# A change to a kernel

A Trainium2 kernel in raw Bass. Each change is traced through the code before it is run; then its result is given, and at the end why.

## The inputs

From the reference program:

~~~python
D_MODEL = 2048
BATCH = 1
SEQ = 128
DEPTH = 1
DEC_BATCH = 1
DEC_SEQ = 128
PAST_LEN = 128
GRID_W = 64
NORM_EPS = 1e-6
M_HEADS = 4
M_QK = 128
M_V = 256
M_CHUNK = 64
M_QK_W = M_HEADS * M_QK
M_V_W = M_HEADS * M_V
M_GATES = 4 * M_HEADS
A_HEADS = 16
A_KV = 4
A_GROUP = A_HEADS // A_KV
A_HD = 64
A_Q_W = A_HEADS * A_HD
A_KV_W = A_KV * A_HD
WINDOW = 128
ROPE_THETA = 10000.0
D_FF = 5632
N_MOD = 9
IN_SIZES = (M_QK_W, M_QK_W, M_V_W, M_V_W, M_GATES, A_Q_W, A_KV_W, A_KV_W, D_MODEL, D_MODEL)
IN_COLS = 2 * M_QK_W + 2 * M_V_W + M_GATES + A_Q_W + 2 * A_KV_W + 2 * D_MODEL
kernel_name = 'hybrid_mlstm_swa_flow_step'
~~~

The reference program's inputs, by name, type and shape:

~~~text
x_prompt: float32 [1, 128, 2048]
x_sample: float32 [1, 128, 2048]
cache_attn_k: float32 [1, 1, 128, 4, 64]
cache_attn_v: float32 [1, 1, 128, 4, 64]
state_mlstm_C: float32 [1, 1, 2, 4, 256, 128]
state_mlstm_n: float32 [1, 1, 2, 4, 128]
state_mlstm_m: float32 [1, 1, 2, 4]
c: float32 [1, 2048]
c_ctx: float32 [2048]
ada_w: float32 [1, 2048, 18432]
ada_b: float32 [1, 18432]
norm_ffn1_w: float32 [1, 2048]
ffn1_wi: float32 [1, 2048, 11264]
ffn1_wo: float32 [1, 5632, 2048]
norm_mix_w: float32 [1, 2048]
w_in: float32 [1, 2048, 8720]
mlstm_gate_b: float32 [1, 16]
mlstm_norm_w: float32 [1, 1024]
attn_q_norm_w: float32 [1, 64]
attn_k_norm_w: float32 [1, 64]
attn_sink: float32 [1, 16]
w_proj_m: float32 [1, 1024, 2048]
w_proj_a: float32 [1, 1024, 2048]
w_out: float32 [1, 2048, 2048]
norm_ffn2_w: float32 [1, 2048]
ffn2_wi: float32 [1, 2048, 11264]
ffn2_wo: float32 [1, 5632, 2048]
~~~

## The kernel

This version passes the check below. Parts that the changes do not touch are left out, as marked.

~~~python
from contextlib import ExitStack
import numpy as np
import concourse.bass as bass
from concourse import mybir
F32 = mybir.dt.float32
F32R = mybir.dt.float32r
ALU = mybir.AluOpType
ACT = mybir.ActivationFunctionType
AX = mybir.AxisListType
P = 128
D = 2048
KD = D // P
GROUPS = 2
CTX, LAT = 0, 1
TOK = GROUPS * P
CH = 512
NCH = D // CH
D_FF = 5632
FCH = D_FF // CH
MH, MQK, MV = 4, 128, 256
AH, AKV, HD = 16, 4, 64
NMOD = 9
EPS = 1e-6
GRID_W = 64
NEG = -3.0e38
IN_GATES = 2 * MH * MQK + 2 * MH * MV
VW = MV + 1
ZQ, ZK, ZV = 0, MH * MQK, 2 * MH * MQK
ZO = ZV + MH * VW
ZAQ = ZO + MH * MV
ZAK = ZAQ + AH * HD
ZAV = ZAK + AKV * HD
ZW = ZAV + AKV * HD
ZCH = (ZW - MH) // CH
NG = 4 * MH
# ... lines 36 to 45 left out
Z_ORDER = (0, 1, 2, 3, 6, 7, 8, 4, 5)
RAW, SPL = 4, 4
SH1, SC1, G1, SH2, SC2, G2, SH3, SC3, G3 = range(NMOD)
ADA_PRE = 8
PRE_CHUNKS = [v * 4 + q for q in range(4) for v in (SC1, SH1)] + [4 * G1]
QT = 6
C_ID, C_TRI, C_MASK, C_COS, C_SIN, C_SEL, C_TWO = 0, 128, 384, 640, 704, 768, 800
# ... lines 53 to 76 left out
        self.eng, self.sem, self.n = eng, sem, 0
    def __call__(self, *instructions):
        for ins in instructions:
# ... lines 80 to 82 left out
def build(nc, I, O):
    ctx = ExitStack()
    with ctx:
        def sem(name):
            return ctx.enter_context(nc.semaphore(name))
        def sems(name, n):
            return [sem(f"{name}{i}") for i in range(n)]
        BASE = (nc.sbuf_base + 63) // 64 * 64
        top = [BASE]
        def place(name, shape, dt=F32, at=None):
            if at is not None:
                top[0] = at
            size = 4 * int(np.prod(shape[1:]))
            t = nc.alloc_sbuf_tensor_at(name, shape, dt, offset=top[0])
            top[0] += (size + 31) // 32 * 32
            assert top[0] <= 229344, (name, top[0])
            return t
        x = place("x", [P, GROUPS, D])
# ... lines 101 to 106 stand in the diff
        adacols = place("adacols", [P, NMOD * KD, GROUPS])
        ctile = place("ctile", [P, KD, 32])
        normw = place("normw", [P, 3, KD])
# ... lines 110 to 116 left out
        SLOT = top[0]
        acc = place("acc", [P, GROUPS, D])
# ... lines 119 to 121 left out
        hT_hi = place("hT_hi", [P, 4, TOK], F32R)
        hT_lo = place("hT_lo", [P, 4, TOK], F32R)
        xm = place("xm", [P, KD, TOK], at=AFTER_ACC)
        Z = place("Z", [P, GROUPS, ZW], at=SLOT)
        SCR = top[0]
# ... lines 127 to 133 stand in the diff
        AFTER_ROWS = top[0]
        wg_raw = place("wg_raw", [P, KD, NG])
        wg = place("wg", [P, KD, 2, NG], F32R)
        AFTER_WG = top[0]
        gT = place("gT", [2 * NG, TOK], at=AFTER_ROWS)
        top[0] = AFTER_WG
        gateb = place("gateb", [P, NG])
        END = top[0]
        cache_k = place("cache_k", [P, AKV * HD])
        cache_v = place("cache_v", [P, AKV * HD])
        MN = top[0]
        m_normw = place("m_normw", [P, MH * MV])
        head_tmp = place("head_tmp", [P, AH, HD], at=MN)
        qk_w = place("qk_w", [P, 2, HD])
# ... lines 148 to 163 left out
        stat = place("stat", [P, 3, 2 * (AH + AKV)])
# ... lines 165 to 176 left out
        k_dup = place("k_dup", [P, 3, AKV, 2, HD], at=SCR)
        kTz_ctx = place("kTz_ctx", [P, AKV, 2, P])
        prob = place("prob", [P, 2, CH])
        kTz_lat = place("kTz_lat", [P, AKV, 2, 2 * P], at=SCR + 16480)
# ... lines 181 to 187 stand in the diff
        sga0 = Z[:, LAT, 0:GROUPS * CH].rearrange("p (g c) -> p g c", g=GROUPS)
        mix = place("mix", [P, GROUPS, D], at=SLOT + 16384)
        n_new = place("n_new", [2, MH * P], at=SCR + 16480 + 8256)
        ps = nc.alloc_psum_tensor("ps", [P, 8, CH], F32)
        gate_dram = nc.dram_tensor("gate_dram", (3, KD, GROUPS, P), F32).ap()
        ident = cst[:, C_ID:C_ID + P]
# ... lines 194 to 203 left out
        bias_zeroed, xm_act, acol_ready = sem("bias_zeroed"), sem("xm_act"), sem("acol_ready")
# ... lines 205 to 208 left out
        silu_done, h_done, hT_ps, hT_hi_ready, hT_lo_ready, acc_done = (
# ... lines 210 to 215 left out
        z_copied, misc_landed, mnorm_landed = sem("z_copied"), sem("misc_landed"), sem("mnorm_landed")
# ... lines 217 to 228 left out
            sem("v_wk_ready"), sem("state_ps"), sem("state_copied"), sem("state_copied_act"))
        h_var, h_root, hm_ready = sem("h_var"), sem("h_root"), sem("hm_ready")
# ... lines 231 to 236 stand in the diff
        score_ps, neg_max_ready, prob_ready, probT_ps, probT_ready, pv_done, sink_exp, ha_ready = (
            sem("score_ps"), sem("neg_max_ready"), sem("prob_ready"), sem("probT_ps"), sem("probT_ready"),
            sem("pv_done"), sem("sink_exp"), sem("ha_ready"))
        hcT_ps, hcT_hi_ready, hcT_lo_ready = sem("hcT_ps"), sem("hcT_hi_ready"), sem("hcT_lo_ready")
        sgm_ready, sga_ready, gm_used, ga_used, mix_ready = (
            sem("sgm_ready"), sem("sga_ready"), sem("gm_used"), sem("ga_used"), sem("mix_ready"))
        mixT_ps, mixT_hi_ready, mixT_lo_ready = sem("mixT_ps"), sem("mixT_hi_ready"), sem("mixT_lo_ready")
        state_stored, kv_stored, sink_arg = sem("state_stored"), sem("kv_stored"), sem("sink_arg")
# ... lines 245 to 251 left out
        def _(sp):
            def ada_load(n, tiles=range(4)):
                c = PRE_CHUNKS[n]
                if 0 in tiles:
                    at_least(sp, ada_rows_done, n - 1)
                    src = I["ada_b"][0:1, c * CH:(c + 1) * CH].broadcast_to([GROUPS, CH])
                    sp.dma_start(ada_bias[0:GROUPS, n % 2, :], src).then_inc(bias_landed[n % 2], 16)
                for q in tiles:
                    w = I["ada_w"][0].rearrange("(q k p) n -> q p k n", k=4, p=P)[q]
                    at_least(sp, ada_used, 4 * n + q - 3)
                    sp.dma_start(ada_w_sb[:, q, :, :], w[:, :, c * CH:(c + 1) * CH]).then_inc(ada_landed[q], 16)
# ... lines 263 to 267 left out
            def ffn(f, t0):
# ... lines 269 to 273 left out
                def ffn_out(j, ts, tx):
                    src = wo[0].rearrange("(q k p) n -> p q k n", k=4, p=P)
# ... lines 276 to 333 left out
        def _(pool):
# ... lines 335 to 371 left out
            pool.dma_start(O["new_mlstm_m"][0, 0:1, 0, :], mt[P - 1:P, 0, 0:MH]).then_inc(state_stored, 16)
            pool.dma_start(O["new_mlstm_m"][0, 0:1, 1, :], mt[0:1, 1, 0:MH]).then_inc(state_stored, 16)
# ... lines 374 to 378 left out
            pool.dma_start(O["new_mlstm_n"][0, 0].rearrange("d h k -> d (h k)"), n_new[:]).then_inc(state_stored, 16)
            pool.wait_ge(h_squared, GROUPS * MH)
            pool.memset(kTz_ctx[:], 0.0).then_inc(kT_zeroed, 1)
            pool.wait_ge(state_stored, 80)
            pool.memset(kTz_lat[:], 0.0).then_inc(kT_zeroed, 1)
# ... lines 384 to 397 stand in the diff
                z = Z[:, LAT, ZAQ + h0 * HD:ZAQ + h1 * HD].rearrange("p (h d) -> p h d", d=HD)
                z4, t4 = (t.rearrange("p h (a x f) -> p h a x f", a=2, x=2) for t in (z, head_tmp[:, 0:n, :]))
                for half in range(2):
                    for xx in range(2):
                        chain(pool.tensor_tensor(t4[:, :, half, xx, :], z4[:, :, half, 1 - xx, :],
                                                 sin[:, half, xx, :].unsqueeze(1).to_broadcast([P, n, HD // 4]), ALU.mult))
                chain(pool.tensor_tensor(z, z, cst[:, C_COS:C_COS + HD].unsqueeze(1).to_broadcast([P, n, HD]), ALU.mult))
                ins = pool.tensor_tensor(z, z, head_tmp[:, 0:n, :], ALU.add)
# ... lines 406 to 418 stand in the diff
            pool.memset(ada_bias[:], 0.0).then_inc(bias_zeroed, 1)
            pool.wait_ge(units_done, U_OUT)
            pool.wait_ge(gate_stored, 32)
            gate_load(1)
            pool.wait_ge(gate_rows_ready, FCH + 1)
            gate_store(2, 0)
            pool.wait_ge(gate_stored, 48)
            pool.wait_ge(ada_used, 4 * NMOD * NCH)
            pool.wait_ge(x_updated, 2 * NCH)
            gate_load(2)
        @blk.tensor
        def _(pe):
# ... lines 431 to 448 left out
            def ada_T(c):
                pe.wait_ge(ada_blk_ready, c + 1)
                pe.transpose(ps[:, 7, P:2 * P], ada_rows_sb[:, 0:P], ident).then_inc(ada_T_done, 1)
            def norm(s):
# ... lines 453 to 459 stand in the diff
                        if g == LAT:
# ... lines 461 to 475 left out
            def unit(us, ux, hi, lo, kb, banks, first, last, halves=(0, 1), groups=(CTX, LAT)):
                pe.wait_ge(lo_ready, us + ux + 1)
                slot = us % SPL
                for kk in halves:
                    for g in groups:
                        a_hi = hi[:, kb + kk, g * P:(g + 1) * P]
                        a_lo = lo[:, kb + kk, g * P:(g + 1) * P]
                        out = ps[:, banks + g, :]
                        pe.matmul(out, a_hi, w_hi[:, slot, kk, :], start=(first and kk == 0), stop=False)
                        pe.matmul(out, a_hi, w_lo[:, slot, kk, :], start=False, stop=False)
                        mm = pe.matmul(out, a_lo, w_hi[:, slot, kk, :], start=False, stop=(last and kk == 1))
                if 1 in halves and LAT in groups:
                    mm.then_inc(units_done, 1)
                return mm
# ... lines 490 to 516 left out
            def ffn(f, u0, stage):
                def ffn_in(i, us, ux, ada=None):
# ... lines 519 to 543 left out
                    if not first:
                        pe.wait_ge(silu_done, FCH * f + i)
                    x_chunk(us, ux, 0, g_between, stage if first else None)
                    if not first:
                        pe.wait_ge(h_done, FCH * f + i)
                        pe.wait_ge(acc_done, 45 * f + 4 * i - 3)
# ... lines 550 to 558 stand in the diff
                            else:
                                pe.wait_ge(h_done, FCH * f + j + 2)
# ... lines 561 to 566 stand in the diff
                    if epilogue:
# ... lines 568 to 574 stand in the diff
                    pe.wait_ge(h_done, FCH * f + i + 1)
                    if not isinstance(i, int) or i:
# ... lines 577 to 581 left out
                    mm.then_inc(hT_ps, 1)
# ... lines 583 to 818 left out
            def new_norm():
                pe.wait_ge(inter_added, 8)
                for hd in range(MH):
                    mm = pe.matmul(ps[0:2, 4, hd * P:(hd + 1) * P], wk[:, hd, :], Z[:, CTX, ZK + hd * MQK:ZK + (hd + 1) * MQK],
                                   start=True, stop=True)
# ... lines 824 to 840 stand in the diff
                for kv in range(AKV):
                    mm = pe.transpose(ps[:, (4, 5, 0)[n], kv * P:(kv + 1) * P],
                                      k_dup[:, n, kv, :, :].rearrange("p a d -> p (a d)"), ident)
# ... lines 844 to 879 left out
            def attention(i):
                if i < 12:
                    scores(i)
                if 1 <= i <= 12:
                    prob_transposes(i - 1)
                if i >= 2:
                    values(i - 2)
# ... lines 887 to 906 left out
            for b in range(64):
# ... lines 908 to 943 left out
                if b == 15:
# ... lines 945 to 970 stand in the diff
                pe.wait_ge(sga_ready, n)
                x_chunk(U_MERGE + 8, ux, 2)
                pe.wait_ge(gm_used, n)
                for k in range(4):
                    unit(U_MERGE + 16 + k, ux, hcT_hi, hcT_lo, 2 * k, 4, k == 0, k == 3)
                pe.wait_ge(mix_ready, n)
                for k in range(4):
# ... lines 978 to 985 stand in the diff
                for k in range(8 if n < NCH - 1 else 4):
# ... lines 987 to 997 left out
        def _(act):
            chain = Chain(act, act_chain)
# ... lines 1000 to 1008 left out
            def ada_load(c, par, tiles=range(4)):
                src = I["ada_b"][0:1, bass.ds(c * CH, CH)].broadcast_to([GROUPS, CH])
                if 0 in tiles:
                    at_least(act, ada_rows_done, c - 1)
                    act.dma_start(ada_bias[0:GROUPS, par, :], src).then_inc(bias_landed[par], 16)
                for q in tiles:
                    w = I["ada_w"][0].rearrange("(q k p) n -> q p k n", k=4, p=P)[q]
                    at_least(act, ada_used, 4 * c + q - 3)
                    act.dma_start(ada_w_sb[:, q, :, :], w[:, :, bass.ds(c * CH, CH)]).then_inc(ada_landed[q], 16)
# ... lines 1018 to 1030 left out
            def norm0_quarter(q):
# ... lines 1032 to 1038 left out
                for b in range(2):
                    for g in range(GROUPS):
                        k = 4 * q + 2 + b
                        ins = act.activation(xm[:, k, g * P:(g + 1) * P], xm[:, k, g * P:(g + 1) * P], ACT.Identity,
# ... lines 1043 to 1047 left out
            def norm(s, sh, u0):
                base = 4 + 8 * (s - 1)
                def modulate(j, g):
                    act.wait_ge(norm_ps, norm_done(s, g, j))
                    for b in range(2):
                        k = 2 * j + b
                        ins = act.activation(xm[:, k, g * P:(g + 1) * P], ps[:, j, b * TOK + g * P:b * TOK + (g + 1) * P],
# ... lines 1055 to 1080 left out
                hi(7, 8)
            def ffn(f, u0):
# ... lines 1083 to 1088 stand in the diff
                        if not isinstance(i, int) or k or i:
                            split(us + k + AHEAD, ux)
# ... lines 1091 to 1098 stand in the diff
                            ada_load(ada + 2, 0, range(2) if last else range(4))
                        if k == 7:
                            act.wait_ge(units_done, us + ux + 8)
                            if not first:
                                act.wait_ge(h_done, FCH * f + i)
# ... lines 1104 to 1132 left out
                else:
                    ffn_in(0, u0, 0, g3={0: 4 * G3, 8: 4 * G3 + 1})
                    step(1, 0, g3={0: 4 * G3 + 2, 8: 4 * G3 + 3})
                with act.Fori(2, FCH - 1) as i:
                    step(i, (i - 1) * 24)
# ... lines 1138 to 1144 stand in the diff
                    root_table()
                    for n in range(2):
# ... lines 1147 to 1163 left out
            for n, name in enumerate(("c_ctx", "c", "norm_ffn1_w", "norm_mix_w", "norm_ffn2_w")):
                src = I[name].rearrange("(k p) -> k p", p=P) if len(I[name].shape) == 1 else \
# ... lines 1166 to 1192 left out
            def evict(n):
                c, banks = Z_ORDER[n], (0, 2, 0, 2, 6, 6, 6, 4, 6)[n]
                act.wait_ge(units_done, U_IN + 8 * n + 8)
                src = ps[:, banks:banks + 2, :]
                if c in (2, 3):
                    o = ZV + 2 * (c - 2) * VW
                    dst = Z[:, :, o:o + 2 * VW].rearrange("p g (h v) -> p g h v", h=2)[:, :, :, 0:MV]
                    src = src.rearrange("p g (h v) -> p g h v", h=2)
# ... lines 1201 to 1222 left out
            def decays_of(i):
# ... lines 1224 to 1226 left out
                for hd in range(MH):
                    ins = act.activation(decays[:, i % 2, hd, :], ps[:, 4 + i % 2, hd * P:(hd + 1) * P], ACT.Exp,
# ... lines 1229 to 1236 left out
            def exps(i):
                act.wait_ge(neg_max_ready, i + 1)
                at_least(act, probT_ps, i - 1)
                heads, keys = (4, P) if i < 4 else (2, 2 * P)
                for c in range(heads):
                    col = 4 * i + c if i < 4 else AH + 2 * (i - 4) + c
                    ins = act.activation(prob[:, i % 2, c * keys:(c + 1) * keys], ps[:, i % 2, c * keys:(c + 1) * keys],
                                         ACT.Exp, bias=neg_max[:, col:col + 1], accum_out=row_sum[:, col:col + 1])
                ins.then_inc(prob_ready, 1)
            def sink_exps(g):
                act.wait_ge(sink_arg, g + 1)
                act.activation(stat[:, 1, 0:AH], stat[:, 0, 0:AH], ACT.Exp).then_inc(sink_exp, 1)
# ... lines 1249 to 1252 left out
            for b in range(64):
# ... lines 1254 to 1266 left out
                if b == 15:
                    act.wait_ge(inter_added, 8)
                    for n in range(2):
                        act.wait_ge(state_ps, n + 1)
                        act.copy(c_new[:, 0, 4 * n:4 * n + 4, :].rearrange("p a k -> p (a k)"), ps[:, 2 + n, :]).then_inc(state_copied_act, 1)
                if b in (17, 18):
                    act.wait_ge(den_ready, 1)
                    for c in range(4 * (b - 17), 4 * (b - 17) + 4):
                        act.activation(num[:, c, 0:MV], num[:, c, 0:MV], ACT.Copy, scale=den[:, c:c + 1]).then_inc(fw_ready, 1)
                if b in (20, 21):
                    for c in range(4 * (b - 20), 4 * (b - 20) + 4):
                        g, o = c // MH, ZV + (c % MH) * VW
                        act.wait_ge(h_summed, c + 1)
                        act.activation(num[:, c, 0:MV], Z[:, g, o:o + MV], ACT.Square, accum_out=hstat[:, 0, c:c + 1]).then_inc(h_squared, 1)
                if b == 24:
                    act.wait_ge(h_var, 1)
                    act.activation(hstat[:, 2, :], hstat[:, 1, :], ACT.Sqrt).then_inc(h_root, 1)
# ... lines 1284 to 1300 stand in the diff
                    evict(4 + b // 8)
                if b == 47:
                    act.wait_ge(units_done, U_MERGE + 8)
                    act.activation(sgm[:], ps[:, 6:8, :], ACT.Sigmoid).then_inc(sgm_ready, 1)
                if b == 55:
                    act.wait_ge(units_done, U_MERGE + 16)
                    act.activation(sga0, ps[:, 6:8, :], ACT.Sigmoid).then_inc(sga_ready, 1)
            def blocks_hi(hi, src_ps, done):
                for j in range(8):
                    act.wait_ge(src_ps, j + 1)
                    act.copy(hi[:, 2 * j:2 * j + 2, :].rearrange("p a t -> p (a t)"), ps[:, j, :]).then_inc(done, 1)
            def merge(n, ux):
                for k in range(24):
                    split(U_MERGE + k + AHEAD, ux)
                    if k == 7:
                        act.wait_ge(units_done, U_MERGE + 8 + ux)
                        act.wait_ge(mix_ready, n)
                        act.activation(sgm[:], ps[:, 0:2, :], ACT.Sigmoid).then_inc(sgm_ready, 1)
                    if k == 15:
                        act.wait_ge(units_done, U_MERGE + 16 + ux)
                        act.activation(sga[:], ps[:, 2:4, :], ACT.Sigmoid).then_inc(sga_ready, 1)
            with act.Fori(1, NCH) as n:
                merge(n, n * 24)
# ... lines 1324 to 1329 stand in the diff
                    for g in range(GROUPS):
                        sumsq(2, n, g)
# ... lines 1332 to 1340 left out
        def _(dve):
            chain = Chain(dve, dve_chain)
# ... lines 1343 to 1361 left out
            def ada_cols(c):
                dve.wait_ge(ada_T_done, c + 1)
                at = PRE_CHUNKS[c] if isinstance(c, int) and c < ADA_PRE else c
# ... lines 1365 to 1387 left out
            def norm0_quarter(q):
# ... lines 1389 to 1395 left out
                for b in range(2):
                    for g in range(GROUPS):
                        k = 4 * q + b
                        ins = dve.tensor_scalar(xm[:, k, g * P:(g + 1) * P], xm[:, k, g * P:(g + 1) * P],
# ... lines 1400 to 1408 left out
            def norm(s, sh, u0):
                def modulate(j, g):
                    dve.wait_ge(norm_ps, norm_done(s, g, j))
                    for b in range(2):
                        k = 2 * j + b
                        ins = dve.tensor_scalar(xm[:, k, g * P:(g + 1) * P], ps[:, j, b * TOK + g * P:b * TOK + (g + 1) * P],
# ... lines 1415 to 1433 left out
                modulate(6, LAT)
                lows(4, 5)
                split(u0 + 3, 0)
# ... lines 1437 to 1446 stand in the diff
                        ada_rows(c, c % 2, 16 * (c // 2 + 1))
                    if v >= 7 and m == 2:
# ... lines 1449 to 1481 left out
                def ffn_out(j, us, ux, between=None):
                    for k in range(8):
                        split(us + k + AHEAD, ux)
                        if k % 2:
                            n = k // 2
                            c = slice(n * CH, (n + 1) * CH)
                            banks = 4 if n % 2 == 0 else 2
                            dve.wait_ge(units_done, us + ux + k + 1)
                            dve.wait_ge(acc_done, 45 * f + 4 * j + n + 1)
                            dve.tensor_tensor(acc[:, :, c], acc[:, :, c], ps[:, banks:banks + 2, :], ALU.add).then_inc(acc_done, 1)
                            if between:
                                between(n)
                def ffn_end(us):
                    done = 45 * f + 4 * (FCH - 1) + 1
                    cols = [slice(n * CH, (n + 1) * CH) for n in range(NCH)]
                    def gated(n):
                        c = cols[n]
# ... lines 1499 to 1512 stand in the diff
                        else:
                            chain(ins)
                        chain(dve.tensor_tensor(acc[:, g, c], acc[:, g, c], gate_bc[:, g, c], ALU.mult))
                        dve.scalar_tensor_tensor(x[:, g, c], acc[:, g, c], 0.5, x[:, g, c], ALU.mult, ALU.add).then_inc(
                            x_updated if g == LAT else x_ctx, 1)
                    def fourth_gated(g):
                        return dve.tensor_tensor(acc[:, g, cols[3]], ps[:, 6 + g, :], gate_bc[:, g, cols[3]], ALU.mult)
                    def fourth_added(g):
# ... lines 1521 to 1527 stand in the diff
                    chain(gated(3))
# ... lines 1529 to 1751 left out
            def gated_head(c):
                g, o, v = c // MH, (c % MH) * MV, ZV + (c % MH) * VW
                zh = Z[:, g, v:v + MV]
                dve.wait_ge(zo_ready, 1)
                return dve.scalar_tensor_tensor(zh, zh, hstat[:, 3, c:c + 1], Z[:, g, ZO + o:ZO + o + MV], ALU.mult, ALU.mult)
            def key_columns(n):
                dst, o = ((kTz_ctx, 0), (kTz_lat, 0), (kTz_lat, P))[n]
                dve.wait_ge(kT_zeroed, 2)
                dve.wait_ge(atT_ps, 5 + n)
                for a in range(2):
                    r = slice(64 * a, 64 * a + 64)
                    ins = dve.tensor_copy(dst[r, :, a, o:o + P], ps[r, (4, 5, 0)[n], :].rearrange("p (k s) -> p k s", k=AKV))
                ins.then_inc(kT_copied, 1)
            def maxima(i):
                heads = 4 if i < 4 else 2
                col = 4 * i if i < 4 else AH + 2 * (i - 4)
                mx = neg_max[:, col:col + heads]
                dve.wait_ge(score_ps, i + 1)
                chain(dve.tensor_reduce(mx, ps[:, i % 2, :].rearrange("p (h s) -> p h s", h=heads), AX.X, ALU.max))
                chain(dve.tensor_tensor(mx, mx, sink[:, col % AH:col % AH + heads], ALU.max))
                dve.tensor_scalar(mx, mx, -1.0, None, ALU.mult).then_inc(neg_max_ready, 1)
            def probT_copy(i):
                dve.wait_ge(probT_ps, i + 1)
                at_least(dve, pv_done, i - 1)
                dve.tensor_copy(probT[:, i % 2, :], ps[:, 2 + i % 2, :]).then_inc(probT_ready, 1)
            def sink_args(g):
                dve.wait_ge(neg_max_ready, (4, 12)[g])
                dve.tensor_tensor(stat[:, 0, 0:AH], sink[:], neg_max[:, AH * g:AH * (g + 1)], ALU.add).then_inc(sink_arg, 1)
            def normalised(g):
# ... lines 1781 to 1784 left out
                dve.tensor_tensor(Z[:, g, ZAQ:ZAK].rearrange("p (h d) -> p h d", d=HD),
                                  ps[:, 4:6, :].rearrange("p a (h d) -> p (a h) d", d=HD),
                                  stat[:, 2, 0:AH].unsqueeze(2).to_broadcast([P, AH, HD]), ALU.mult).then_inc(ha_ready, 1)
            def mixed_lo(j):
                dve.wait_ge(hcT_hi_ready, j + 1)
                dve.tensor_tensor(hcT_lo[:, 2 * j:2 * j + 2, :].rearrange("p a t -> p (a t)"),
                                  ps[:, (0, 1, 2, 3, 2, 3, 0, 1)[j], :],
# ... lines 1792 to 1800 stand in the diff
                    dve.wait_ge(ada_used, 4 * 4 * G3)
                    dve.tensor_copy(CT[:, :, MV:MV + 1].rearrange("p n a -> p (n a)"), ps[:, 4, 40:40 + 2 * MH]).then_inc(CT_copied, 1)
# ... lines 1803 to 1832 left out
                if b in (21, 22):
                    dve.wait_ge(z_copied, 6)
                    head_squares(b - 21, 0, AH)
                if b == 23:
                    dve.wait_ge(h_squared, GROUPS * MH)
                    dve.tensor_scalar(hstat[:, 1, :], hstat[:, 0, :], 1.0 / MV, EPS, ALU.mult, ALU.add).then_inc(h_var, 1)
                if b == 24:
                    dve.wait_ge(z_copied, 7)
                    for g in range(GROUPS):
                        head_squares(g, AH, AKV)
                    dve.tensor_scalar(stat[:, 0, :], stat[:, 0, :], 1.0 / HD, EPS, ALU.mult, ALU.add).then_inc(qk_var, 1)
# ... lines 1844 to 1875 stand in the diff
                    dve.wait_ge(kv_stored, 32)
                if b == 59:
                    dve.wait_ge(units_done, U_MERGE + 20)
                    dve.wait_ge(sgm_ready, 1)
                    dve.tensor_tensor(sgm[:], sgm[:], ps[:, 4:6, :], ALU.mult).then_inc(gm_used, 1)
                if b == 63:
                    dve.wait_ge(units_done, U_MERGE + 24)
                    dve.wait_ge(sga_ready, 1)
                    dve.tensor_tensor(sga0, sga0, ps[:, 6:8, :], ALU.mult).then_inc(ga_used, 1)
                    dve.wait_ge(ga_used, 1)
                    dve.tensor_tensor(mix[:, :, 0:CH], sgm[:], sga0, ALU.add).then_inc(mix_ready, 1)
# ... lines 1887 to 1938 left out
def kernel(**inputs):
# ... lines 1940 to 1942 left out
    arrays, I, O = {}, {}, {}
    for name in INPUTS + ["consts"]:
        a = np.ascontiguousarray(shape_constants() if name == "consts" else inputs[name])
        arrays[f"in_{name}"] = a
        I[name] = nc.dram_tensor(f"in_{name}", a.shape, F32, kind="ExternalInput").ap()
    for name, shape in OUTPUTS:
        O[name] = nc.dram_tensor(f"out_{name}", shape, F32, kind="ExternalOutput").ap()
# ... lines 1950 to 1952 left out
~~~

## The check

Each version is built for the chip and then run in the instruction-level simulator with its race detector on. The run must end, and the outputs must be finite and agree with the reference within bounds. A version can fail by a data race, a semaphore race, a deadlock, NaN or inf, wrong values, a read of memory that it has not written, or a refusal by the build. The simulator fills memory that was never written with NaN and refuses most reads of bytes that still belong to an earlier tile.

## Change 1, to the kernel above

~~~diff
--- before.py
+++ after.py
@@ -101,6 +101,7 @@
         xT_hi = place("xT_hi", [P, KD, TOK], F32R)
         xT_lo = place("xT_lo", [P, KD, TOK], F32R)
         raw_w = place("raw_w", [P, RAW, 4, CH])
+        W_AT = top[0]
         w_hi = place("w_hi", [P, SPL, 2, CH], F32R)
         w_lo = place("w_lo", [P, SPL, 2, CH], F32R)
         cst = place("cst", [P, C_W])
@@ -127,7 +128,7 @@
         ada_w_sb = place("ada_w_sb", [P, 4, 4, CH])
         AFTER_ADA = top[0]
         gate_bc = place("gate_bc", [P, GROUPS, D], at=SCR + 16384)
-        y_tmp = place("y_tmp", [P, GROUPS, CH], at=SCR)
+        y_tmp = place("y_tmp", [P, GROUPS, CH], at=SCR + 32768 + 4096)
         top[0] = AFTER_ADA
         ada_bias = place("ada_bias", [P, 2, CH])
         ada_rows_sb = place("ada_rows_sb", [P, CH])
@@ -181,7 +182,7 @@
         qT = place("qT", [P, GROUPS, AH // 2, P], at=SCR + 16480 + 8256 + 2048)
         probT = place("probT", [P, 2, CH])
         assert top[0] <= END
-        hcT_hi = place("hcT_hi", [P, KD, TOK], F32R, at=SCR)
+        hcT_hi = place("hcT_hi", [P, KD, TOK], F32R, at=SCR + (W_AT - SCR) % 256)
         hcT_lo = place("hcT_lo", [P, KD, TOK], F32R)
         sgm = place("sgm", [P, GROUPS, CH], at=SLOT)
         sga = place("sga", [P, GROUPS, CH])
@@ -231,6 +232,7 @@
         ones_ready, zo_ready, qk_rinv, pool_chain, den_ready, fw_ready, h_summed, h_squared = (
             sem("ones_ready"), sem("zo_ready"), sem("qk_rinv"), sem("pool_chain"), sem("den_ready"), sem("fw_ready"),
             sem("h_summed"), sem("h_squared"))
+        ctx_scaled = sem("ctx_scaled")
         kT_zeroed, qk_var, qk_root, rope_done, k_dup_ready = (
             sem("kT_zeroed"), sem("qk_var"), sem("qk_root"), sem("rope_done"), sem("k_dup_ready"))
         atT_ps, qT_copied, kT_copied = sem("atT_ps"), sem("qT_copied"), sem("kT_copied")
@@ -384,14 +386,10 @@
             chain = Chain(pool, pool_chain)
             HN = AH + AKV
             pool.wait_ge(qk_rinv, 1)
-            for g in range(GROUPS):
-                z = Z[:, g, ZAQ:ZAV].rearrange("p (h d) -> p h d", d=HD)
-                chain(pool.tensor_tensor(z, z, stat[:, 2, HN * g:HN * (g + 1)].unsqueeze(2).to_broadcast([P, HN, HD]), ALU.mult))
-                for n, (h0, h1) in enumerate(((0, AH), (AH, HN))):
-                    ins = pool.tensor_tensor(z[:, h0:h1], z[:, h0:h1], qk_w[:, n:n + 1, :].to_broadcast([P, h1 - h0, HD]), ALU.mult)
-                    chain(ins)
-            pool.dma_start(O["new_attn_k"][0, 0].rearrange("s k d -> s (k d)"), Z[:, CTX, ZAK:ZAV]).then_inc(kv_stored, 16)
-            pool.dma_start(O["new_attn_v"][0, 0].rearrange("s k d -> s (k d)"), Z[:, CTX, ZAV:ZW]).then_inc(kv_stored, 16)
+            zl = Z[:, LAT, ZAQ:ZAV].rearrange("p (h d) -> p h d", d=HD)
+            chain(pool.tensor_tensor(zl, zl, stat[:, 2, HN:2 * HN].unsqueeze(2).to_broadcast([P, HN, HD]), ALU.mult))
+            for n, (h0, h1) in enumerate(((0, AH), (AH, HN))):
+                chain(pool.tensor_tensor(zl[:, h0:h1], zl[:, h0:h1], qk_w[:, n:n + 1, :].to_broadcast([P, h1 - h0, HD]), ALU.mult))
             sin = cst[:, C_SIN:C_SIN + HD].rearrange("p (a x f) -> p a x f", a=2, x=2)
             for h0, h1 in ((0, AH), (AH, HN)):
                 n = h1 - h0
@@ -406,13 +404,16 @@
                 if h0 == 0:
                     chain(ins)
             ins.then_inc(rope_done, 1)
+            pool.wait_ge(ctx_scaled, 3)
+            pool.dma_start(O["new_attn_k"][0, 0].rearrange("s k d -> s (k d)"), Z[:, CTX, ZAK:ZAV]).then_inc(kv_stored, 16)
+            pool.dma_start(O["new_attn_v"][0, 0].rearrange("s k d -> s (k d)"), Z[:, CTX, ZAV:ZW]).then_inc(kv_stored, 16)
             pool.wait_ge(rope_done, 1)
             pool.dma_start(m_normw[:], all_rows(I["mlstm_norm_w"], MH * MV)).then_inc(mnorm_landed, 16)
             pool.wait_ge(mnorm_landed, 16)
-            pool.wait_ge(z_copied, ZCH)
-            for g in range(GROUPS):
-                zo = Z[:, g, ZO:ZO + MH * MV]
-                ins = pool.tensor_tensor(zo, zo, m_normw[:], ALU.mult)
+            for c in range(2):
+                pool.wait_ge(z_copied, ZCH - 1 + c)
+                zo = Z[:, :, ZO + c * CH:ZO + (c + 1) * CH]
+                ins = pool.tensor_tensor(zo, zo, m_normw[:, c * CH:(c + 1) * CH].unsqueeze(1).to_broadcast([P, GROUPS, CH]), ALU.mult)
             ins.then_inc(zo_ready, 1)
             pool.wait_ge(mix_ready, NCH)
             pool.memset(acc[:], 0.0).then_inc(acc_done, 1)
@@ -453,7 +454,7 @@
                 for g in range(GROUPS):
                     pe.wait_ge(diag_ready, 2 * s + g + 1)
                     for j in range(8):
-                        if s == 1 and g == 0 and j in (1, 7):
+                        if s == 1 and g == 0 and j in (5, 7):
                             pe.wait_ge(acc_done, 44 + j // 7)
                         if s == 2 and g == 0 and j == 3:
                             pe.wait_ge(y_read, 1)
@@ -550,9 +551,9 @@
                     x_chunk(us + 8, ux, 2, u_between)
                 def ffn_out(j, us, ux, epilogue=False, between=None):
                     for n in range(2 if epilogue else NCH):
-                        banks = 4 if n % 2 == 0 else 2
+                        banks = 2 * n if epilogue else (4 if n % 2 == 0 else 2)
                         if n == 0:
-                            pe.wait_ge(hT_lo_ready, FCH * f + j + 1)
+                            pe.wait_ge(hT_lo_ready, (FCH + 1) * f + j + 1)
                         elif n == 1:
                             if epilogue:
                                 pe.wait_ge(acc_done, 45 * f + 4 * j + 1)
@@ -561,6 +562,8 @@
                         else:
                             pe.wait_ge(acc_done, 45 * f + 4 * j + n)
                         for k in range(2):
+                            if n == 0 and k == 1 and epilogue:
+                                pe.wait_ge(hT_lo_ready, (FCH + 1) * f + j + 2)
                             unit(us + 2 * n + k, ux, hT_hi, hT_lo, 2 * k, banks, k == 0, k == 1)
                         if between:
                             between(n)
@@ -568,7 +571,7 @@
                         for g in range(GROUPS):
                             for n in range(2, NCH):
                                 for k in range(2):
-                                    mm = unit(us + 2 * n + k, ux, hT_hi, hT_lo, 2 * k, (0, 6)[n - 2], k == 0, k == 1, groups=(g,))
+                                    mm = unit(us + 2 * n + k, ux, hT_hi, hT_lo, 2 * k, 2 * n, k == 0, k == 1, groups=(g,))
                                 if g == CTX:
                                     mm.then_inc(ctx_done, 1)
                 def h_transposes(i):
@@ -824,17 +827,19 @@
                 mm.then_inc(state_ps, 1)
             def attn_T(n):
                 if n == 0:
-                    pe.wait_ge(rope_done, 1)
+                    pe.wait_ge(ctx_scaled, 3)
                     pe.wait_ge(state_copied, 3)
                     pe.wait_ge(state_copied_act, 2)
                 g = n // 2
+                if n == 2:
+                    pe.wait_ge(rope_done, 1)
                 for j in range(4):
                     o = ZAQ + (4 * (n % 2) + j) * P
                     mm = pe.transpose(ps[:, n, j * P:(j + 1) * P], Z[:, g, o:o + P], ident)
                 mm.then_inc(atT_ps, 1)
             def keys_T(n):
-                pe.wait_ge(k_dup_ready, n + 1)
                 if n == 0:
+                    pe.wait_ge(k_dup_ready, 3)
                     pe.wait_ge(z_copied, 8)
                 if n == 2:
                     pe.wait_ge(qT_copied, 1)
@@ -945,26 +950,18 @@
                     new_state(2)
                     new_state(3)
                     new_norm()
-                if b == 36:
+                if b == 37:
                     for n in range(4):
                         attn_T(n)
-                if b == 37:
+                if b == 38:
                     for n in range(3):
                         keys_T(n)
-                if 39 <= b <= 52:
-                    attention(b - 39)
-                if b in (53, 54, 56, 57):
-                    j = 2 * (53, 54, 56, 57).index(b)
+                if 40 <= b <= 53:
+                    attention(b - 40)
+                if b in (54, 55, 57, 58):
+                    j = 2 * (54, 55, 57, 58).index(b)
                     mixed_T(j)
                     mixed_T(j + 1)
-            def blocks_T(at, done):
-                for j in range(8):
-                    if j == 6:
-                        pe.wait_ge(sgm_ready, 1)
-                    for b in range(2):
-                        for g in range(GROUPS):
-                            mm = pe.transpose(ps[:, j, b * TOK + g * P:b * TOK + (g + 1) * P], at(g, 2 * j + b), ident)
-                    mm.then_inc(done, 1)
             def merge(n, ux):
                 pe.wait_ge(sgm_ready, n)
                 x_chunk(U_MERGE, ux, 0)
@@ -978,8 +975,19 @@
                     unit(U_MERGE + 20 + k, ux, hcT_hi, hcT_lo, 8 + 2 * k, 6, k == 0, k == 3)
             with pe.Fori(1, NCH) as n:
                 merge(n, n * 24)
-            pe.wait_ge(mix_ready, NCH)
-            blocks_T(lambda g, k: mix[:, g, k * P:(k + 1) * P], mixT_ps)
+            for j in range(8):
+                if j == 0:
+                    pe.wait_ge(mix_ready, NCH - 1)
+                    pe.wait_ge(sga_ready, NCH)
+                if j == 4:
+                    pe.wait_ge(gm_used, NCH)
+                if j == 6:
+                    pe.wait_ge(mix_ready, NCH)
+                for b in range(2):
+                    for g in range(GROUPS):
+                        k = 2 * j + b
+                        mm = pe.transpose(ps[:, j, b * TOK + g * P:b * TOK + (g + 1) * P], mix[:, g, k * P:(k + 1) * P], ident)
+                mm.then_inc(mixT_ps, 1)
             for n in range(NCH):
                 if n >= 2:
                     pe.wait_ge(x_updated, NCH + n - 1)
@@ -1083,6 +1091,10 @@
                 def hT_hi_of(i):
                     act.wait_ge(hT_ps, FCH * f + i + 1)
                     act.copy(hT_hi[:].rearrange("p (a b) t -> p a (b t)", a=2), ps[:, 4:6, :]).then_inc(hT_hi_ready, 1)
+                def hT_hi_last():
+                    act.wait_ge(hT_ps, FCH * (f + 1))
+                    for a in range(2):
+                        act.copy(hT_hi[:, 2 * a:2 * a + 2, :].rearrange("p b t -> p (b t)"), ps[:, 4 + a, :]).then_inc(hT_hi_ready, 1)
                 def ffn_in(i, us, ux, ada=None, last=False, g3=None):
                     first = isinstance(i, int) and i == 0
                     for k in range(16):
@@ -1091,8 +1103,7 @@
                         if not first and k == (2 if isinstance(i, int) else 0):
                             hT_hi_of(i - 1)
                         if g3 is not None and k in g3:
-                            act.wait_ge(bias_zeroed, 2)
-                            ada_load(g3[k], g3[k] % 2)
+                            ada_load(g3[k], g3[k] % 2, range(2, 4) if g3[k] == 4 * G3 else range(4))
                         if ada is not None and k == 2:
                             ada_load(ada + 1, 1)
                         if ada is not None and k == 14:
@@ -1138,7 +1149,7 @@
                 step(FCH - 1, (FCH - 2) * 24, True)
                 for k in range(5):
                     if k == 0:
-                        hT_hi_of(FCH - 1)
+                        hT_hi_last()
                         act.wait_ge(h_done, FCH * f + FCH)
                     split(u0 + 16 + 24 * (FCH - 1) + k + AHEAD, 0)
                 if f == 0:
@@ -1284,17 +1295,17 @@
                 if b == 25:
                     act.wait_ge(qk_var, 1)
                     act.activation(stat[:, 1, :], stat[:, 0, :], ACT.Sqrt).then_inc(qk_root, 1)
-                if b == 37:
+                if b == 38:
                     for n in range(4):
                         act.wait_ge(atT_ps, n + 1)
                         act.copy(qT[:, n // 2, 4 * (n % 2):4 * (n % 2) + 4, :].rearrange("p a t -> p (a t)"),
                                  ps[:, n, :]).then_inc(qT_copied, 1)
-                if 40 <= b <= 51:
-                    exps(b - 40)
-                if b in (44, 51):
-                    sink_exps(b // 51)
-                if b in (54, 55, 57, 58):
-                    j = 2 * (54, 55, 57, 58).index(b)
+                if 41 <= b <= 52:
+                    exps(b - 41)
+                if b in (45, 52):
+                    sink_exps(b // 52)
+                if b in (55, 56, 58, 59):
+                    j = 2 * (55, 56, 58, 59).index(b)
                     mixed_hi(j)
                     mixed_hi(j + 1)
                 if b % 8 == 7 and b < 40:
@@ -1324,6 +1335,9 @@
             blocks_hi(xT_hi, mixT_ps, mixT_hi_ready)
             for k in range(8 * NCH - 3):
                 split(U_OUT + k + AHEAD, 0)
+                if k == 6:
+                    act.wait_ge(bias_zeroed, 2)
+                    ada_load(4 * G3, 0, range(2))
                 if k % 8 == 4 and k > 8:
                     n = k // 8 - 1
                     act.wait_ge(x_updated, NCH + n + 1)
@@ -1437,10 +1451,16 @@
                 lows(6, 7)
             def ffn(f, u0):
                 def hT_lo_of(i):
-                    dve.wait_ge(hT_hi_ready, FCH * f + i + 1)
+                    dve.wait_ge(hT_hi_ready, (FCH + 1) * f + i + 1)
                     dve.tensor_tensor(hT_lo[:].rearrange("p (a b) t -> p a (b t)", a=2), ps[:, 4:6, :],
                                       hT_hi[:].bitcast(F32).rearrange("p (a b) t -> p a (b t)", a=2),
                                       ALU.subtract).then_inc(hT_lo_ready, 1)
+                def hT_lo_last():
+                    for a in range(2):
+                        dve.wait_ge(hT_hi_ready, (FCH + 1) * f + FCH + a)
+                        dve.tensor_tensor(hT_lo[:, 2 * a:2 * a + 2, :].rearrange("p b t -> p (b t)"), ps[:, 4 + a, :],
+                                          hT_hi[:, 2 * a:2 * a + 2, :].bitcast(F32).rearrange("p b t -> p (b t)"),
+                                          ALU.subtract).then_inc(hT_lo_ready, 1)
                 def g3_step(v):
                     c, m = 4 * G3 + (v - 7) // 8, (v - 7) % 8
                     if v >= 7 and m == 0:
@@ -1499,14 +1519,14 @@
                         chain(dve.tensor_tensor(acc[:, :, c], acc[:, :, c], gate_bc[:, :, c], ALU.mult))
                         return dve.scalar_tensor_tensor(x[:, :, c], acc[:, :, c], 0.5, x[:, :, c], ALU.mult, ALU.add)
                     def both(n):
-                        c, banks = cols[n], (4, 2)[n]
+                        c, banks = cols[n], 2 * n
                         dve.wait_ge(units_done, us + 2 * n + 2)
                         dve.tensor_tensor(acc[:, :, c], acc[:, :, c], ps[:, banks:banks + 2, :], ALU.add).then_inc(acc_done, 1)
                         dve.wait_ge(acc_done, done + n + 1)
                         gated(n).then_inc(x_updated, 1)
                     def third(g):
                         c = cols[2]
-                        ins = dve.tensor_tensor(acc[:, g, c], acc[:, g, c], ps[:, g, :], ALU.add)
+                        ins = dve.tensor_tensor(acc[:, g, c], acc[:, g, c], ps[:, 4 + g, :], ALU.add)
                         if g == LAT:
                             ins.then_inc(acc_done, 1)
                             dve.wait_ge(acc_done, done + 3)
@@ -1521,7 +1541,7 @@
                         c = cols[3]
                         dve.scalar_tensor_tensor(x[:, g, c], acc[:, g, c], 0.5, x[:, g, c], ALU.mult, ALU.add).then_inc(
                             x_updated if g == LAT else x_ctx, 1)
-                    hT_lo_of(FCH - 1)
+                    hT_lo_last()
                     split(us + 3, 0)
                     dve.wait_ge(gate_landed, 32 * (2 * f + 1))
                     dve.wait_ge(acc_done, done)
@@ -1792,9 +1812,11 @@
                                   hcT_hi[:, 2 * j:2 * j + 2, :].bitcast(F32).rearrange("p a t -> p (a t)"),
                                   ALU.subtract).then_inc(hcT_lo_ready, 1)
             for b in range(64):
-                if 40 <= b <= 51:
-                    maxima(b - 40)
-                if b == 45:
+                if b in (39, 40):
+                    key_columns(2 * (b - 39))
+                if 41 <= b <= 52:
+                    maxima(b - 41)
+                if b == 46:
                     normalised(CTX)
                 split(U_B + b + AHEAD, 0)
                 if b == 0:
@@ -1844,32 +1866,42 @@
                 if b == 25:
                     dve.wait_ge(qk_root, 1)
                     dve.reciprocal(stat[:, 2, :], stat[:, 1, :]).then_inc(qk_rinv, 1)
-                if b == 26:
+                if b in (26, 27, 28):
+                    zc = Z[:, CTX, ZAQ:ZAV].rearrange("p (h d) -> p h d", d=HD)
+                    if b == 26:
+                        dve.wait_ge(qk_rinv, 1)
+                        dve.tensor_tensor(zc, zc, stat[:, 2, 0:HN].unsqueeze(2).to_broadcast([P, HN, HD]), ALU.mult).then_inc(ctx_scaled, 1)
+                    else:
+                        n, (h0, h1) = ((0, (0, AH)), (1, (AH, HN)))[b - 27]
+                        dve.wait_ge(ctx_scaled, 1)
+                        dve.tensor_tensor(zc[:, h0:h1], zc[:, h0:h1], qk_w[:, n:n + 1, :].to_broadcast([P, h1 - h0, HD]),
+                                          ALU.mult).then_inc(ctx_scaled, 1)
+                if b == 29:
                     dve.wait_ge(h_root, 1)
                     chain(dve.reciprocal(hstat[:, 3, :], hstat[:, 2, :]))
-                if b == 36:
-                    dve.wait_ge(rope_done, 1)
+                if b in (30, 31, 37):
+                    n = {30: 0, 31: 2, 37: 1}[b]
+                    src = (Z[:, CTX, ZAK:ZAV], Z[:, LAT, ZAK:ZAV], cache_k[:])[n]
+                    dve.wait_ge(ctx_scaled, 3)
                     dve.wait_ge(h_squared, GROUPS * MH)
-                    for n, src in enumerate((Z[:, CTX, ZAK:ZAV], Z[:, LAT, ZAK:ZAV], cache_k[:])):
-                        dve.tensor_copy(k_dup[:, n, :, :, :], src.rearrange("p (k d) -> p k d", d=HD).unsqueeze(2).to_broadcast([P, AKV, 2, HD])
-                                        ).then_inc(k_dup_ready, 1)
-                if b == 38:
-                    key_columns(0)
+                    if b == 37:
+                        dve.wait_ge(rope_done, 1)
+                    dve.tensor_copy(k_dup[:, n, :, :, :], src.rearrange("p (k d) -> p k d", d=HD).unsqueeze(2).to_broadcast([P, AKV, 2, HD])
+                                    ).then_inc(k_dup_ready, 1)
+                if b == 39:
                     key_columns(1)
-                if b == 39:
-                    key_columns(2)
-                if 41 <= b <= 52:
-                    probT_copy(b - 41)
-                if b in (44, 51):
-                    sink_args(b // 51)
-                if 44 <= b <= 51:
-                    ins = gated_head(b - 44)
-                    if b == 51:
+                if 42 <= b <= 53:
+                    probT_copy(b - 42)
+                if b in (45, 52):
+                    sink_args(b // 52)
+                if 45 <= b <= 52:
+                    ins = gated_head(b - 45)
+                    if b == 52:
                         ins.then_inc(hm_ready, 1)
-                if b == 53:
+                if b == 54:
                     normalised(LAT)
-                if b in (54, 55, 57, 58):
-                    j = 2 * (54, 55, 57, 58).index(b)
+                if b in (55, 56, 58, 59):
+                    j = 2 * (55, 56, 58, 59).index(b)
                     mixed_lo(j)
                     mixed_lo(j + 1)
                 if b == 58:
~~~

### Trace

1. Hunks in order.
   - Placement: `W_AT` is a new name. `y_tmp` moves to SCR+36864. `hcT_hi`/`hcT_lo` shift by `(W_AT - SCR) % 256`. A semaphore `ctx_scaled` is added.
   - Pool: the CTX half of the q/k scaling leaves. The kv stores wait on `ctx_scaled`. The ZO product is split by column chunk.
   - PE: norm waits use j in (5,7). The ffn epilogue uses banks 0,2,4,6 with a split `hT_lo_ready` wait. `attn_T` and `keys_T` waits change. Attention moves one block later. `blocks_T` is replaced by an inline loop with staged waits.
   - ACT: `hT_hi_last` is added. Tiles 0,1 of ada chunk 32 load in the out phase. Block numbers shift.
   - DVE: `hT_lo_last` and new epilogue banks; CTX scaling at b 26..28; `k_dup` at 30, 31, 37; block shifts.

2. `y_tmp`. `ada_w_sb` takes SCR..+32768, `ada_bias` +32768..36864, `ada_rows_sb` ..38912, `wg_raw` ..39936, `wg` ..41984. `y_tmp` is 4096 bytes, +36864..40960, so it overlaps `ada_rows_sb`, `wg_raw` and half of `wg`. It misses `gate_bc` (+16384..32768) and `ada_bias`. The gate weights belong to the input stage. Rows of chunk 32 come from DVE in ffn 1, after the out phase. The accesses of `y_tmp` are left out; nothing printed conflicts.

3. `hcT` shift. The shift is below 256, so `hcT_hi` may end at +16384+224=16608, reaching `kTz_lat` (+16480), and `hcT_lo` may end at +32992, within `qT` (+26784..34976). Can `kTz_lat` still be read when it is written? ACT writes only after `hcT_ps`, which PE raises at b=54 or later, and the last `values` runs at b=53 on PE. The Trainium skill states that matmuls complete in program order. The reads are finished; closed. The tail over `ada_bias` is rewritten only after `mix_ready` NCH.

4. Early ada load. At k==6 of the out phase ACT waits `bias_zeroed` 2, which pool raises after `pool.wait_ge(mix_ready, NCH)`. Mix 4 needs every merge unit, so the `hcT_hi` bytes under tiles 0,1 (SCR..+16384) are no longer read. `at_least(act, ada_used, 4*32+q-3)` asks 125 and 126; DVE waited for 4*4*G3=128 earlier. `gate_bc` lies under tiles 2,3, which still load in ffn 1. Chunk 32 gets bias once and each tile once, so landed counts keep their values. The removed wait is covered by the earlier one on the same queue.

5. Epilogue counts. Per ffn, `hT_hi_of` gives 10 increments (i=0..9) and `hT_hi_last` 2, total 12=FCH+1. DVE waits 12f+i+1, then 12f+11 and 12f+12. PE at j=10 waits 12f+11, then 12f+12 before k=1. Unit k=0 reads blocks 0,1, exactly the a=0 half (bank 4). ACT reads bank 5 while DVE reads bank 4, so no collision. `hT_ps` still rises once per i, and `hT_hi_last` waits 11(f+1). The lines inside `h_transposes` are left out.

6. Epilogue banks. n=0 writes 0,1: was h finished with them? `h_transposes(10)` waits `h_done` 11f+11; closed. n=1 writes 2,3 after `acc_done` 45f+41, which is the memset plus 40 adds, the last reading bank 2. n=2 writes 4,5 after the second `hT_lo_ready`, when ACT and DVE have both read them. n=3 remains 6,7. DVE reads 2*n, 4+g, 6+g, matching.

7. Norm s=1. `acc_done` runs 41, 42 (n=0), 43 (n=1), 44 (third LAT, bank 5), 45. j=5 waits 44 and j=7 waits 45. Banks 0..3 are read by `both` ahead of the CTX x that `diag_ready` follows; banks 4 and 6 are CTX reads, ahead of it too. Consistent.

8. Final mix transposes. `mix_ready` 3 covers columns below 1536, k<12, j<6. Banks 0..3 were the sigmoids' inputs; `sga_ready` 4 follows `sgm_ready` 4 on ACT. Banks 4,5: `gm_used` 4. Banks 6,7 and columns 1536 up: `mix_ready` 4. ACT now may write `xT_hi` sooner: are merge units still reading it? Its gate is `mixT_ps`, on a transpose behind all merge matmuls in PE order; closed.

9. CTX scaling on DVE. b=26 waits `qk_rinv` 1, and b=27 and 28 wait `ctx_scaled` 1 and touch disjoint heads, raising it to 3. The readers (`attn_T`, the kv DMA, `k_dup`) all wait 3. Pool's q/k scaling touches only LAT now. `HN` is assigned in the pool function; a DVE assignment is not printed, and lines 1343 to 1751 are mostly left out, so this stays open. The same holds for a DVE wait on `misc_landed` before `qk_w` and `cache_k` are read: the new b=31 copy no longer sits behind `rope_done`.

10. `k_dup`. It is 6144 bytes from SCR. At b=30 the old data is `num` and its neighbour; is `h_squared` enough? The pool clears `kTz_ctx` at +6144..10240 on the same `h_squared` wait. The remaining users of SCR..+6144 have their placements left out. n=0,2,1 get CTX, cache, LAT; LAT waits `rope_done`; PE waits the total 3 before any of them. The three increments share one queue.

11. `keys_T` and `key_columns`. PE b=37 does `attn_T`, and b=38 `keys_T`, whose n=2 waits `qT_copied` 1 from ACT b=38. ACT needs only `atT_ps` 1, raised at b=37. DVE takes columns 0, 1 at b=39 and 2 at the top of b=40. PE scores start at b=40, maxima at 41. No cycle.

12. The shift through the tail. PE 40..53, ACT and `maxima` 41..52, `probT_copy` 42..53: all plus one. `normalised(CTX)` at 46 needs values(3) at PE 45 and the sink exp at ACT 45. `normalised(LAT)` at 54 needs PE 53. `mixed_T` runs at 54, 55, 57, 58 and the copies at 55, 56, 58, 59. Block pairs j=0..3 are complete by DVE 56 and j=4..7 by 59. Units at b=56..59 take j=0..3, units at 60..63 take j=4..7. At b=56 DVE splits ahead first, which depends only on PE units before 56, so it reaches `mixed_lo` without PE's unit 56. At b=59 `mixed_lo` precedes the wait on U_MERGE+20. No deadlock.

13. Pool ZO. ZCH=(4612-4)/512=9; `Z_ORDER` ends 4, 5, the two ZO chunks. `z_copied` 8 and 9 match c=0 and 1. Operands are SBUF with a broadcast of one dimension; legal. `m_normw` loads after `rope_done`, when `head_tmp` is free, and `qk_w` lies beyond it at MN+4096. The kv DMAs wait 3, and DVE waits `kv_stored` 32 before mix overwrites Z.

14. Weighing. No printed line yields a failure. The riskiest new accesses are the early ada tile load over `hcT_hi`, closed by `mix_ready` NCH behind `bias_zeroed` 2, and the early `cache_k` and `qk_w` reads on DVE, which rest on left-out waits. The forecast is a pass.

Verdict before the run: it passes the check (chance of passing: 77 in 100).

### Result

The version passed the check. It also gave the right result on a Trainium2 chip.

## Why change 1 passed

A near version failed with a data race:

~~~text
PsumBankConflict: PSUM bank conflict (core 0): PE WRITE(ps) and the earlier Activation READ(ps) both use PSUM bank 5, partitions 0-31, and nothing orders them: the earlier instruction is Activation instruction #428 and engine PE is only synchronized with Activation instructions through #427.
Prior Instruction I-6958 : ACT TensorCopy out=[dt.float32r@hT_hi_68_set+512:[[1024, 128], [1, 512]]] in=[dt.float32@ps_set+2560:[[4096, 128], [1, 512]]]  update:S[hT_hi_ready]++1
[cut]
~~~

From that version to this one:

~~~diff
--- before.py
+++ after.py
@@ -455,5 +455,5 @@
                     pe.wait_ge(diag_ready, 2 * s + g + 1)
                     for j in range(8):
-                        if s == 1 and g == 0 and j in (1, 7):
+                        if s == 1 and g == 0 and j in (5, 7):
                             pe.wait_ge(acc_done, 44 + j // 7)
                         if s == 2 and g == 0 and j == 3:
@@ -552,5 +552,5 @@
                 def ffn_out(j, us, ux, epilogue=False, between=None):
                     for n in range(2 if epilogue else NCH):
-                        banks = 4 if n % 2 == 0 else 2
+                        banks = 2 * n if epilogue else (4 if n % 2 == 0 else 2)
                         if n == 0:
                             pe.wait_ge(hT_lo_ready, (FCH + 1) * f + j + 1)
@@ -572,5 +572,5 @@
                             for n in range(2, NCH):
                                 for k in range(2):
-                                    mm = unit(us + 2 * n + k, ux, hT_hi, hT_lo, 2 * k, (0, 6)[n - 2], k == 0, k == 1, groups=(g,))
+                                    mm = unit(us + 2 * n + k, ux, hT_hi, hT_lo, 2 * k, 2 * n, k == 0, k == 1, groups=(g,))
                                 if g == CTX:
                                     mm.then_inc(ctx_done, 1)
@@ -1520,5 +1520,5 @@
                         return dve.scalar_tensor_tensor(x[:, :, c], acc[:, :, c], 0.5, x[:, :, c], ALU.mult, ALU.add)
                     def both(n):
-                        c, banks = cols[n], (4, 2)[n]
+                        c, banks = cols[n], 2 * n
                         dve.wait_ge(units_done, us + 2 * n + 2)
                         dve.tensor_tensor(acc[:, :, c], acc[:, :, c], ps[:, banks:banks + 2, :], ALU.add).then_inc(acc_done, 1)
@@ -1527,5 +1527,5 @@
                     def third(g):
                         c = cols[2]
-                        ins = dve.tensor_tensor(acc[:, g, c], acc[:, g, c], ps[:, g, :], ALU.add)
+                        ins = dve.tensor_tensor(acc[:, g, c], acc[:, g, c], ps[:, 4 + g, :], ALU.add)
                         if g == LAT:
                             ins.then_inc(acc_done, 1)
~~~

The tightest place is the ffn epilogue. The split `hT_lo_ready` wait lets PE run unit n=0, k=0 after only the a=0 half of h has been copied. The a=1 half still sits in bank 5, where ACT copies it and DVE then subtracts from it. `banks = 2 * n if epilogue else (4 if n % 2 == 0 else 2)` sends n=0 to banks 0,1 and n=1 to 2,3. Banks 4,5 are written only at n=2, behind `pe.wait_ge(hT_lo_ready, (FCH + 1) * f + j + 2)`.

The near version kept `banks = 4` for n=0. Its LAT matmul wrote bank 5 with ACT ordered only through #427, the a=0 copy. The message names #428, which reads `ps_set+2560` (5*512, bank 5) and writes `hT_hi_68_set+512` (block 2): the a=1 copy. PE had not waited for it. That the PE write is the n=0 LAT matmul is likely; its instruction is cut.

The deciding rule is in the message and in the Trainium skill's PSUM page: two engines on one bank and quadrant must be ordered, since on the chip accesses that coincide raise a collision error. By that page the near version would also risk harm on a chip (not run). The readers follow the move: `both` uses `2 * n` and `third` uses `4 + g`.

The trace in hindsight. Steps 5 and 6 decided it: unit k=0 reads only the a=0 half, n=0 writes banks 0,1, and "n=2 writes 4,5 after the second `hT_lo_ready`". Recounted: 12 increments per ffn, waits 12f+11 and 12f+12, `acc_done` 45f+41 as the memset plus 40 adds. Step 14 ranked the early ada load and the early `cache_k` and `qk_w` reads as riskiest and left out the bank move that the near run exposes.

Steps 2, 5, 9 and 10 rested on left-out lines: `y_tmp` accesses, `h_transposes`, `HN` and the `misc_landed` wait on DVE, the tenants under `k_dup`. Steps 7 and 12 also leaned on unprinted code, the producer of `diag_ready` and the value of `AHEAD`. The pass settles these for the simulator's run.

To carry over. When one wait for a PSUM-sourced copy is split into halves, check that the matmul released by the first half writes no bank from which the second half is still to be read by ACT or DVE.
